# A change to a kernel

A Trainium2 kernel in Tile for eight cores. Each change is traced through the code before it is run; then its result is given, and at the end why.

## The inputs

From the reference program:

~~~python
D_MODEL = 1024
BATCH = 1
SEQ = 1024
DEPTH = 1
CHUNK = 64
N_META = 16
EPS = 1e-6
NEG = -1e30
ML_HEADS = 4
ML_DQK = 128
ML_DV = 256
ML_CONV = 4
GATE_CAP = 15.0
RT_HEADS = 4
RT_DQK = 128
RT_DV = 256
ROPE_BASE = 10000.0
D_MIX = ML_HEADS * ML_DV + RT_HEADS * RT_DV
COLUMN_SIZES = (
    ML_HEADS * ML_DQK,
    ML_HEADS * ML_DQK,
    ML_HEADS * ML_DV,
    ML_HEADS * ML_DV,
    ML_HEADS,
    ML_HEADS,
    RT_HEADS * RT_DQK,
    RT_HEADS * RT_DQK,
    RT_HEADS * RT_DV,
    RT_HEADS * RT_DV,
)
D_IN = sum(COLUMN_SIZES)
D_FF = 2816
FFN_CONV = 3
kernel_name = "hymba_mlstm_retention_convffn"
_drawn_inputs = setup_float32
def setup_float32(seed: int = 0) -> dict:
    key = jax.random.key(0)
    ks = jax.random.split(key, 20)
    f32 = jnp.float32
    nrm = lambda k, s, sc: jax.random.normal(k, s, f32) * sc
    return {
        "x": nrm(ks[0], (BATCH, SEQ, D_MODEL), 1.0),
        "meta_tokens": nrm(ks[1], (N_META, D_MODEL), 1.0),
        "norm_mix_g": 1.0 + nrm(ks[2], (DEPTH, D_MODEL), 0.02),
        "w_in": nrm(ks[3], (DEPTH, D_MODEL, D_IN), D_MODEL ** -0.5),
        "ml_conv_w": nrm(ks[4], (DEPTH, ML_CONV, 2 * ML_HEADS * ML_DQK), ML_CONV ** -0.5),
        "ml_b_i": nrm(ks[5], (DEPTH, ML_HEADS), 0.1),
        "ml_b_f": jnp.linspace(3.0, 6.0, ML_HEADS, dtype=f32)[None, :] + nrm(ks[6], (DEPTH, ML_HEADS), 0.1),
        "ml_norm_g": 1.0 + nrm(ks[7], (DEPTH, ML_HEADS * ML_DV), 0.02),
        "rt_norm_g": 1.0 + nrm(ks[8], (DEPTH, RT_HEADS * RT_DV), 0.02),
        "w_out": nrm(ks[9], (DEPTH, D_MIX, D_MODEL), D_MIX ** -0.5),
        "norm_ffn_g": 1.0 + nrm(ks[10], (DEPTH, D_MODEL), 0.02),
        "w_up": nrm(ks[11], (DEPTH, D_MODEL, D_FF), D_MODEL ** -0.5),
        "w_gate": nrm(ks[12], (DEPTH, D_MODEL, D_FF), D_MODEL ** -0.5),
        "ffn_conv_w": nrm(ks[13], (DEPTH, FFN_CONV, D_FF), FFN_CONV ** -0.5),
        "w_down": nrm(ks[14], (DEPTH, D_FF, D_MODEL), D_FF ** -0.5),
        "norm_final_g": 1.0 + nrm(ks[15], (D_MODEL,), 0.02),
    }
def setup_float32(seed=0):
    import zlib
    import numpy as np
    out = dict(_drawn_inputs(seed))
    spreads = {}
    factors = {'ml_b_i': 64.0,
     'ml_norm_g': 81.505,
     'rt_norm_g': 77.357,
     'norm_ffn_g': 12.533,
     'norm_final_g': 23.495}
    for name, (base, spread) in spreads.items():
        noise = np.random.default_rng([zlib.crc32(name.encode()), seed]).standard_normal(out[name].shape)
        drawn = base * np.exp(spread * noise) if base else spread * noise
        out[name] = __import__('jax').numpy.asarray(drawn.astype(out[name].dtype))
    for name, factor in factors.items():
        out[name] = (out[name] * factor).astype(out[name].dtype)
    return out
def setup_inputs():
    return {k: jnp.asarray(v).astype(jnp.bfloat16) for k, v in setup_float32(0).items()}
~~~

## The kernel

This version passes the check below. Parts that the changes do not touch are left out, as marked.

~~~python
import numpy as np
import ml_dtypes
import concourse.bass as bass
import concourse.tile as tile
from concourse import mybir
BF = mybir.dt.bfloat16
F32 = mybir.dt.float32
ACT = mybir.ActivationFunctionType
OP = mybir.AluOpType
AX = mybir.AxisListType
ALL = ("core_a", "core_b", "hbm")
GROUPS = [list(range(8))]
NEG = -1e30
EPS = 1e-6
T = 1040
def input_shard_spec():
    return {
        "w_up": (None, None, ALL),
        "w_gate": (None, None, ALL),
        "ffn_conv_w": (None, None, ALL),
    }
PC = {}
def _percore():
    cols = [("fe2", 1), ("oh", 8), ("c15f", 9), ("addli", 9), ("ftab", 9), ("nftab", 9), ("lgtab", 9), ("f", 1), ("f1", 1),
            ("fh", 1), ("f1h", 1), ("fe", 1), ("d3", 8)]
    n = 0
# ... lines 27 to 32 left out
    for c in range(8):
        f = 1.0 if c < 4 else 0.0
        h = c % 4
        def put(k, v):
            a, b = PC[k]
            tab[c, :, a:b] = v
# ... lines 39 to 52 left out
        put("fe", f * 1e-3)
        put("fe2", f * 1e-6)
        d3 = np.zeros(8)
        d3[3] = d3[7] = 1 - f
        put("d3", d3)
    return tab
def _rope():
    d = 128
    inv = (10000.0 ** (-np.arange(0, d, 2, dtype=np.float64) / d))
    pos = np.arange(T) + 48.0
    ang = pos[None, :] * inv[:, None]
    tab = np.zeros((2, 128, 2, T), np.float32)
    tab[0, :, 0, :] = 0.5
    tab[1, :, 0, :] = np.concatenate([np.cos(ang)] * 2, 0)
    tab[1, :, 1, :] = np.concatenate([np.sin(ang)] * 2, 0)
    return tab.astype(ml_dtypes.bfloat16)
def _cbf():
    ident = np.eye(128)
    P = np.zeros((128, 128))
# ... lines 72 to 75 left out
    E = np.zeros((128, 9, 128))
# ... lines 77 to 81 left out
def _cf32():
    tri = (np.arange(128)[:, None] <= np.arange(128)[None, :]).astype(np.float32)
    return np.concatenate([tri, np.eye(128), np.ones((128, 128))], 1).astype(np.float32)
def kernel(tc, ins, outs):
    nc = tc.nc
    out = outs[0]
    V, S, G, PE, SY = nc.vector, nc.scalar, nc.gpsimd, nc.tensor, nc.sync
    MM = PE.matmul
# ... lines 90 to 94 left out
    NPC = pctab.shape[2]
# ... lines 96 to 103 left out
    with contextlib.ExitStack() as es:
        cp = es.enter_context(tc.sbuf_pool(name="const", bufs=1))
        ep_cm = tc.sbuf_pool(name="early", bufs=1)
        ep = ep_cm.__enter__()
        wk_cm = tc.sbuf_pool(name="worke", bufs=2)
        wk = wk_cm.__enter__()
        pst = es.enter_context(tc.psum_pool(name="pst", bufs=1))
        pmm = es.enter_context(tc.psum_pool(name="pmm", bufs=3))
        pgp = es.enter_context(tc.psum_pool(name="pgp", bufs=1))
        pat = es.enter_context(tc.psum_pool(name="pat", bufs=3))
        misc = pgp.tile([128, 512], F32, name="misc")
        mpos = [0]
        def mcol(n):
            a = mpos[0]
            mpos[0] += n
            assert mpos[0] <= 512
            return misc[:, a:a + n]
        def ptp(shape, dt=BF):
            return pst.tile(shape, dt, name="tp", tag="tp")
        def pab(shape):
            return pat.tile(shape, BF, name="atb", tag="at")
        def pm(shape):
            return pmm.tile(shape, F32, name="mm", tag="mm")
        def pa(shape):
            return pat.tile(shape, F32, name="at", tag="at")
        xp_cm = tc.sbuf_pool(name="xp", bufs=1, side="right")
        xp = xp_cm.__enter__()
        xm = xp.tile([16, 1024], BF, name="xm")
        xb = [xp.tile([128, 1024], BF, name=f"xb{i}") for i in range(8)]
        wvo = ep.tile([128, 8, 512], BF, name="wvo")
        wqk = ep.tile([128, 8, 256], BF, name="wqk")
        wg = ep.tile([128, 8, 8], BF, name="wg")
        g1 = cp.tile([128, 8], BF, name="g1")
        cb = cp.tile([128, 1664], BF, name="cb")
        cf = cp.tile([128, 384], F32, name="cf")
        pc = cp.tile([128, NPC], F32, name="pc")
        rope = ep.tile([128, 2, T], BF, name="rope")
        vecs = cp.tile([64, 128], BF, name="vecs")
        b8 = cp.tile([128, 8], BF, name="b8")
# ... lines 143 to 146 left out
        S.dma_start(out=cb[:, 0:128], in_=d_cb[:, 0:128])
        SY.dma_start(out=xb[0][:], in_=x[0, 0:128, :])
        SY.dma_start(out=xb[1][:], in_=x[0, 128:256, :])
        S.dma_start(out=xm[:], in_=ins["meta_tokens"][:, :])
# ... lines 151 to 157 left out
        for i in range(5, 8):
            SY.dma_start(out=xb[i][:], in_=x[0, i * 128:(i + 1) * 128, :])
        G.dma_start(out=b8[:, 0:4], in_=ins["ml_b_i"][0:1, :].broadcast_to([128, 4]))
        G.dma_start(out=b8[:, 4:8], in_=ins["ml_b_f"][0:1, :].broadcast_to([128, 4]))
        SY.dma_start(out=vecs[0:4, :], in_=cw[0][:, bass.ds(head * 128, 128)])
        SY.dma_start(out=vecs[4:8, :], in_=cw[0][:, bass.ds(head * 128 + 512, 128)])
# ... lines 164 to 175 left out
        own = [cp.tile([66, 1024], BF, name=f"own{i}") for i in range(2)]
        for hf in range(2):
            SY.dma_start(out=own[hf][0:64, :], in_=x[0][bass.ds(pid * 64 + hf * 512, 64), :])
        SY.dma_start(out=own[0][64:66, :], in_=ins["meta_tokens"][14:16, :])
        wo = cp.tile([128, 16, 1024], BF, name="wo")
# ... lines 181 to 183 left out
        wu = cp.tile([128, 8, 704], BF, name="wu")
        SY.dma_start(out=wu[:, :, 0:352], in_=ins["w_up"][0].rearrange("(k p) n -> p k n", p=128))
        SY.dma_start(out=wu[:, :, 352:704], in_=ins["w_gate"][0].rearrange("(k p) n -> p k n", p=128))
        wd = cp.tile([128, 8, 3, 1024], BF, name="wd")
        wdr = ins["w_down"][0].rearrange("(c f) n -> f c n", c=8)
# ... lines 189 to 199 left out
        onesf = cf[:, 256:384]
        def pcc(k):
            a, b = PC[k]
            return pc[:, a:b]
        nhalf = cp.tile([128, 8], F32, name="nhalf")
        V.memset(nhalf[:], -0.5)
        lowc = cp.tile([9, 128], F32, name="lowc")
        V.memset(lowc[:], -3e38)
        lne = cp.tile([128, 2], F32, name="lne")
        V.memset(lne[:, 0:1], float(np.log(1e-6)))
        V.memset(lne[:, 1:2], 1.0)
        wgs = ep.tile([128, 8, 2], BF, name="wgs")
        def fold_g():
            V.tensor_tensor(wg[:], wg[:], g1[:].unsqueeze(2).broadcast_to([128, 8, 8]), OP.mult)
            wgt = ep.tile([128, 8, 8], F32, name="wgt")
            V.tensor_tensor(wgt[:], wg[:], pcc("oh")[:, None, :].broadcast_to([128, 8, 8]), OP.mult)
            with nc.allow_low_precision(reason="one-hot selection, a single non-zero term"):
              V.tensor_reduce(wgs[:], wgt[:].rearrange("p k (a b) -> p k a b", a=2), AX.X, OP.add)
        def fold_vo(h, eng, ks=range(8)):
            for k in ks:
                eng.tensor_scalar(wvo[:, k, h * 256:h * 256 + 256], wvo[:, k, h * 256:h * 256 + 256], g1[:, k:k + 1], None, OP.mult)
        def fold_qk():
            for k in range(8):
                V.tensor_scalar(wqk[:, k, :], wqk[:, k, :], g1[:, k:k + 1], None, OP.mult)
        vt = gn = dg = bsel = bi15 = None
        def params():
            nonlocal vt, gn, dg, bsel, bi15
            pv = pab([128, 64])
            PE.transpose(pv[:], vecs[:], ident[0:64, 0:64])
            vt = cp.tile([128, 64], F32, name="vt")
            V.tensor_copy(vt[:], pv[:])
            gn = cp.tile([128, 2], F32, name="gn")
            gtmp = cp.tile([128, 2], F32, name="gtmp")
            V.tensor_scalar(gtmp[:], vt[:, 34:36], pcc("f1"), None, OP.mult)
            V.scalar_tensor_tensor(gn[:], vt[:, 32:34], pcc("f"), gtmp[:], OP.mult, OP.add)
            weff = cp.tile([128, 8], F32, name="weff")
            V.scalar_tensor_tensor(weff[:], vt[:, 0:8], pcc("f"), pcc("d3"), OP.mult, OP.add)
            dg = cp.tile([128, 8, 128], BF, name="dg")
            for t in range(8):
                V.tensor_scalar(dg[:, t, :], ident, weff[:, t:t + 1], None, OP.mult)
        def bparams():
            nonlocal bsel, bi15
            bs8 = cp.tile([128, 8], F32, name="bs8")
            V.tensor_tensor(bs8[:], b8[:], pcc("oh"), OP.mult)
            bsel = cp.tile([128, 2], F32, name="bsel")
            V.tensor_reduce(bsel[:], bs8[:].rearrange("p (a b) -> p a b", a=2), AX.X, OP.add)
            bi15 = cp.tile([128, 1], F32, name="bi15")
            V.tensor_scalar(bi15[:], bsel[:, 0:1], 1.0 / 15.0, None, OP.mult)
        uT = ep.tile([128, 8, T], BF, name="uT")
        vaug = ep.tile([128, 9, 258], BF, name="vaug")
        gate = ep.tile([128, 9, 256], BF, name="gate")
        raw = ep.tile([128, 2, T + 3], BF, name="raw")
        qkT = ep.tile([128, 2, T], BF, name="qkT")
        qT = qkT[:, 0, :]
        kT = qkT[:, 1, :]
        V.memset(vaug[:, :, 256:258], 1.0)
        V.memset(raw[:, :, 0:3], 0.0)
        Cf = cp.tile([128, 257], F32, name="Cf")
        Cb = ep.tile([128, 8, 257], BF, name="Cb")
        def chunk_cols(c):
            return (0, 16) if c == 0 else (16 + (c - 1) * 128, 128)
        gpm = mcol(18).rearrange("p (c e) -> p c e", c=9)
        V.memset(gpm[:, 0, :], 0.0)
        fr = {}
        def front1(c):
            n = chunk_cols(c)[1]
            xin = xm if c == 0 else xb[c - 1]
            ss = wk.tile([128, 4], F32, name="ss", bufs=4)
            xn = wk.tile([128, 1024], BF, name="xn", bufs=3)
            fr[c] = (ss, xn, xin, n)
            S.activation(xn[:n], xin[:n], ACT.Square, accum_out=ss[:n, 0:1])
            V.tensor_scalar(ss[:n, 1:2], ss[:n, 0:1], 1.0 / 1024, EPS, OP.mult, OP.add)
            G.tensor_tensor(ss[:n, 2:3], ss[:n, 1:2], nhalf[:n, 0:1], OP.pow)
        def front2(c):
            ss, xn, xin, n = fr[c]
            V.tensor_scalar(xn[:n], xin[:n], ss[:n, 2:3], None, OP.mult)
            tp = pab([128, 8, 128])
            for k in range(8):
                PE.transpose(tp[:, k, 0:n], xn[:n, k * 128:(k + 1) * 128], ident[0:n, 0:n])
            fr[c] = (tp, n)
        def front3(c):
            tp, n = fr[c]
            c0 = chunk_cols(c)[0]
            if c >= 6:
                S.copy(uT[:, :, c0:c0 + n], tp[:, :, 0:n])
            else:
                V.tensor_copy(uT[:, :, c0:c0 + n], tp[:, :, 0:n])
        def gmm(c):
            c0, n = chunk_cols(c)
            for k in range(8):
                MM(gpm[:n, c, :], uT[:, k, c0:c0 + n], wgs[:, k, :], start=(k == 0), stop=(k == 7))
        vt_ = {}
        def vmm(c, first, last, pool):
            if first:
                vt_["v"] = (pool([128, 2, 256]), c)
            p, f = vt_["v"]
            c0, n = chunk_cols(c)
            for k in range(8):
                MM(p[:n, c - f, :], uT[:, k, c0:c0 + n], wvo[:, k, 0:256], start=(k == 0), stop=(k == 7))
            if last:
                S.copy(vaug[:n, f:c + 1, 0:256], p[:n, 0:c + 1 - f, :])
        def omm(c, first, last, pool):
# ... lines 302 to 307 left out
            if last:
                m = c + 1 - f
                th = wk.tile([128, 2, 256], F32, name="th", tag="th", bufs=2)
                S.activation(th[:n, 0:m], p[:n, 0:m, :], ACT.Tanh, scale=0.5)
                Z = wk.tile([128, 2, 256], BF, name="Z", bufs=1)
                S.activation(Z[:n, 0:m], p[:n, 0:m, :], ACT.Identity, scale=pcc("f1h")[:n], bias=pcc("fh")[:n])
                S.activation(th[:n, 0:m], th[:n, 0:m], ACT.Copy, bias=1.0)
                G.tensor_tensor(gate[:n, f:c + 1, :], th[:n, 0:m], Z[:n, 0:m], OP.mult)
        def qk(c0, n):
            p = pm([128, 2, 256])
            for w in range(2):
                if w:
# ... lines 320 to 323 left out
            yield
            a = pm([128, 2, 256])
            b = pm([128, 2, 256])
            for w in range(2):
                for t in range(4):
# ... lines 329 to 331 left out
            th = wk.tile([128, 2, 256], F32, name="thq", tag="th", bufs=2)
            S.activation(th[:, :, 0:n], a[:, :, 0:n], ACT.Tanh, scale=0.5)
            X = wk.tile([128, 2, 256], BF, name="X", bufs=1)
            V.scalar_tensor_tensor(X[:, :, 0:n], th[:, :, 0:n], pcc("fh"), rope[:, 0:1, c0:c0 + n].broadcast_to([128, 2, n]), OP.mult, OP.add)
            V.tensor_tensor(X[:, :, 0:n], a[:, :, 0:n], X[:, :, 0:n], OP.mult)
            r2 = wk.tile([128, 2, 256], BF, name="r2", bufs=1)
            V.tensor_tensor(r2[:, :, 0:n], b[:, :, 0:n], rope[:, 1:2, c0:c0 + n].broadcast_to([128, 2, n]), OP.mult)
            V.tensor_tensor(qkT[:, :, c0:c0 + n], X[:, :, 0:n], r2[:, :, 0:n], OP.add)
        def gates(gs):
            n = 9
            GB = wk.tile([128, 64], F32, name="GB", bufs=1)
            V.memset(GB[:], 0.0)
            gw = wk.tile([128, 6, 9], F32, name="gw", bufs=1)
            t1, LI, z, az, m0, lz = [gw[:, i, :] for i in range(6)]
            V.tensor_scalar(z, gpm[:, :, 1], bsel[:, 1:2], None, OP.add)
            V.scalar_tensor_tensor(az, z, -1.0, z, OP.mult, OP.min)
            S.activation(lz, az, ACT.Exp)
            S.activation(t1, gpm[:, :, 0], ACT.Tanh, scale=1.0 / 15, bias=bi15[:])
            V.scalar_tensor_tensor(m0, z, 0.0, pcc("ftab"), OP.min, OP.mult)
            V.tensor_tensor(m0, m0, pcc("lgtab"), OP.add)
            S.activation(lz, lz, ACT.Ln, bias=lne[:, 1:2])
            V.tensor_tensor(lz, lz, pcc("nftab"), OP.mult)
            V.tensor_tensor(LI, t1, pcc("c15f"), OP.mult)
            V.tensor_tensor(LI, LI, pcc("addli"), OP.add)
            yield
            pB = mcol(9)
            MM(pB, tri, m0, start=True, stop=False)
            MM(pB, tri, lz, start=False, stop=True)
            pr2 = mcol(9)
            MM(pr2[0:1], onesf[:, 0:1], m0, start=True, stop=False)
            MM(pr2[0:1], onesf[:, 0:1], lz, start=False, stop=True)
            V.tensor_tensor(GB[:, 0:9], LI, pB, OP.subtract)
            Bc = wk.tile([128, 9], F32, name="Bc", bufs=1)
            yield
            pT = mcol(128)
            PE.transpose(pT[0:64], GB[:], identf)
            V.tensor_copy(Bc[:], pB)
            M = wk.tile([9, 128], F32, name="M", bufs=1)
            V.tensor_tensor_scan(M[:], pT[0:9], lowc[:], -3e38, OP.max, OP.max)
            yield
            pr = mcol(9)
            MM(pr[0:1], M[:, 127:128], identf[0:9, 0:9], start=True, stop=True)
            mr = wk.tile([1, 64], F32, name="mr", bufs=1)
            V.memset(mr[:], 0.0)
            V.memset(mr[:, 0:1], NEG)
            prs = wk.tile([1, 32], F32, name="prs", bufs=1)
            V.tensor_copy(prs[:, 16:25], pr2[0:1])
            V.tensor_copy(prs[:, 0:9], pr[0:1])
            V.tensor_tensor_scan(mr[:, 1:10], prs[:, 0:9], prs[:, 16:25], NEG, OP.max, OP.add)
            V.tensor_tensor(mr[:, 16:25], mr[:, 0:9], prs[:, 0:9], OP.max)
            V.tensor_tensor(mr[:, 32:41], mr[:, 0:9], mr[:, 16:25], OP.subtract)
            yield
            pcol = mcol(1)
            MM(pcol[0:9], mr[:, 0:9], onesf[0:1, 0:1], start=True, stop=True)
            pbc = mcol(48)
            MM(pbc, onesf[0:1, :], mr[:, 0:48], start=True, stop=True)
            mpc = wk.tile([9, 1], F32, name="mpc", bufs=1)
            V.tensor_copy(mpc[:], pcol[0:9])
            nmu = wk.tile([9, 128], F32, name="nmu", bufs=1)
            Rs = wk.tile([128, 128], BF, name="Rs", bufs=1)
            V.memset(Rs[:], 0.0)
            V.tensor_scalar(nmu[:], M[:], mpc[:], -1.0, OP.max, OP.mult)
            V.tensor_scalar(Rs[0:9, :], M[:], mpc[:], -1.0, OP.max, OP.mult)
            rr = wk.tile([9, 128], F32, name="rr", bufs=1)
            V.tensor_tensor(rr[:], nmu[:], Rs[0:9, :], OP.subtract)
            mid = wk.tile([9, 128], BF, name="mid", bufs=1)
# ... lines 398 to 400 left out
            bc = wk.tile([128, 48], F32, name="bc", bufs=1)
            V.tensor_copy(bc[:], pbc)
            yield
            pmc = mcol(9)
            PE.transpose(pmc, nmu[:], identf[0:9, 0:9])
            gx = wk.tile([128, 5, 9], F32, name="gx", bufs=1)
            Gs, wc, dec, enm, mc = [gx[:, i, :] for i in range(5)]
            V.tensor_scalar(Gs, GB[:, 0:9], float(np.log(128.0 ** -0.5)), None, OP.add)
            V.tensor_tensor(wc, Gs, bc[:, 16:25], OP.subtract)
            S.activation(wc, wc, ACT.Exp)
            S.activation(dec, bc[:, 32:41], ACT.Exp)
            V.tensor_tensor(mc, pmc, Bc[:], OP.subtract)
            S.activation(enm, mc, ACT.Exp, scale=2.0, bias=lne[:, 0:1])
            gs.extend([Rs, Gs, bc, enm, wc, dec])
            yield
        snd = [cp.tile([128, 8, 2, 66], BF, name="sndA"), cp.tile([128, 8, 2, 64], BF, name="sndB")]
        def attn0(gs):
            Rs, Gs, bc, enm, wc, dec = gs
            D = mcol(16)[0:16]
            MM(D, Eh[:, 0, 0:16], Rs[:, 0:16], start=True, stop=False)
            MM(D, ident[:, 0:16], maskb[:, 0:16], start=False, stop=True)
            W = wk.tile([16, 16], BF, name="W0", bufs=1)
            S.activation(W[:], D, ACT.Exp, bias=Gs[0:16, 0:1])
            s = mcol(16)[0:16]
            MM(s, kT[:, 0:16], qT[:, 0:16], start=True, stop=True)
            sT = wk.tile([16, 16], BF, name="sT0", bufs=1)
            V.tensor_tensor(sT[:], s, W[:], OP.mult)
            tk = ptp([128, 8, 128])
            PE.transpose(tk[0:16, 0, :], kT[:, 0:16], ident)
            kw = wk.tile([16, 128], BF, name="kw0", bufs=1)
            V.tensor_scalar(kw[:], tk[0:16, 0, :], wc[0:16, 0:1], None, OP.mult)
            yield
            Z = pa([128, 256])
            dn = mcol(2)
            MM(Z[:], kw[:], vaug[0:16, 0, 0:256], start=True, stop=True)
            MM(dn[:, 0:1], kw[:], vaug[0:16, 0, 256:257], start=True, stop=True)
            MM(dn[0:16, 1:2], sT[:], vaug[0:16, 0, 256:257], start=True, stop=True)
            V.tensor_copy(Cf[:, 0:256], Z[:])
            V.tensor_copy(Cf[:, 256:257], dn[:, 0:1])
            S.copy(Cb[:, 0, :], Cf[:])
            H = pa([16, 256])
            MM(H[:], sT[:], vaug[0:16, 0, 0:256], start=True, stop=True)
            st = wk.tile([16, 6], F32, name="st0", bufs=1)
            V.bn_stats(st[:], H[:])
            mv = wk.tile([16, 2], F32, name="mv0", bufs=1)
            V.bn_aggr(mv[:], st[:])
            ad = wk.tile([16, 4], F32, name="ad0", bufs=1)
            V.tensor_copy(ad[:, 3:4], dn[0:16, 1:2])
            V.scalar_tensor_tensor(ad[:, 0:1], ad[:, 3:4], pcc("fe2")[0:16], ad[:, 3:4], OP.mult, OP.mult)
            V.scalar_tensor_tensor(ad[:, 1:2], ad[:, 0:1], enm[0:16, 0:1], mv[:, 1:2], OP.max, OP.add)
            G.tensor_tensor(ad[:, 2:3], ad[:, 1:2], nhalf[0:16, 0:1], OP.pow)
            y = wk.tile([16, 256], BF, name="y0", bufs=1)
            V.tensor_scalar(y[:], H[:], mv[:, 0:1], ad[:, 2:3], OP.subtract, OP.mult)
            V.tensor_tensor(y[:], y[:], gate[0:16, 0, :], OP.mult)
            yield
            tk = ptp([128, 8, 128])
            for t in range(2):
                PE.transpose(tk[:, 1 + t, 0:16], y[:, t * 128:(t + 1) * 128], ident[0:16, 0:16])
            for t in range(2):
                V.tensor_scalar(snd[0][:, :, t, 0:2], tk[:, 1 + t:2 + t, 14:16].broadcast_to([128, 8, 2]), gn[:, t:t + 1], None, OP.mult)
        def attn(hf, gs):
            Rs, Gs, bc, enm, wc, dec = gs
            cs = halves[hf]
            f = cs[0]
# ... lines 465 to 469 left out
            W = wk.tile([128, 4, 128], BF, name="W", bufs=1)
# ... lines 471 to 475 left out
            E = wk.tile([128, 4, 128], BF, name="E", bufs=1)
# ... lines 477 to 483 left out
            kw = wk.tile([128, 4, 128], BF, name="kw", bufs=1)
            V.tensor_tensor(kw[:, 0:nk], tk[:, 0:nk], wc[:, f:f + nk].unsqueeze(2).broadcast_to([128, nk, 128]), OP.mult)
            s = pa([128, 4, 128])
            for j in range(4):
# ... lines 488 to 492 left out
            yield
            dnu = mcol(4)
            for j in range(nk):
                MM(dnu[:, j:j + 1], kw[:, j, :], vaug[:, cs[j], 256:257], start=True, stop=True)
            dns = wk.tile([128, 8], F32, name="dns", bufs=1)
            V.tensor_copy(dns[:, 0:nk], dnu[:, 0:nk])
            for jp in range(2):
                U = pa([128, 2, 256])
# ... lines 501 to 505 left out
                    MM(U[:, jj, :], kw[:, j, :], vaug[:, c, 0:256], start=True, stop=True)
                for jj in range(2):
                    j = jp * 2 + jj
                    c = cs[j]
                    if c == 8:
                        continue
                    V.scalar_tensor_tensor(Cf[:, 0:256], Cf[:, 0:256], dec[:, c:c + 1], U[:, jj, :], OP.mult, OP.add)
                    V.scalar_tensor_tensor(Cf[:, 256:257], Cf[:, 256:257], dec[:, c:c + 1], dns[:, j:j + 1], OP.mult, OP.add)
                    S.copy(Cb[:, c, :], Cf[:])
                yield
            dnh = mcol(4)
            st = wk.tile([128, 4, 6], F32, name="st", bufs=1)
            mv = wk.tile([128, 4, 2], F32, name="mv", bufs=1)
            ad = wk.tile([128, 4, 4], F32, name="ad", bufs=1)
            y = wk.tile([128, 4, 256], BF, name="y", bufs=1)
            sd = snd[hf]
            o = 2 if hf == 0 else 0
            Hs = []
            for jp in range(2):
                H = pa([128, 2, 256])
                p0 = jp * 2
                p1 = p0 + 2
                for jj in range(2):
                    j = p0 + jj
                    c = cs[j]
                    MM(H[:, jj, :], sT[:, j, :], vaug[:, c, 0:256], start=True, stop=False)
                    MM(H[:, jj, :], qd[:, j, :], Cb[:, c - 1, 0:256], start=False, stop=True)
                    if jj:
                        for i in (p0, p0 + 1):
                            ci = cs[i]
                            MM(dnh[:, i:i + 1], sT[:, i, :], vaug[:, ci, 256:257], start=True, stop=False)
                            MM(dnh[:, i:i + 1], qd[:, i, :], Cb[:, ci - 1, 256:257], start=False, stop=True)
                    V.bn_stats(st[:, j, :], H[:, jj, :])
                    V.bn_aggr(mv[:, j, :], st[:, j, :])
                    if jj == 0:
                        yield
                V.tensor_copy(dns[:, 4 + p0:4 + p1], dnh[:, p0:p1])
                V.scalar_tensor_tensor(ad[:, 0, p0:p1], dns[:, 4 + p0:4 + p1], pcc("fe2"), dns[:, 4 + p0:4 + p1], OP.mult, OP.mult)
                V.tensor_tensor(ad[:, 1, p0:p1], ad[:, 0, p0:p1], enm[:, f + p0:f + p1], OP.max)
                V.tensor_tensor(ad[:, 1, p0:p1], ad[:, 1, p0:p1], mv[:, p0:p1, 1], OP.add)
                G.tensor_tensor(ad[:, 2, p0:p1], ad[:, 1, p0:p1], nhalf[:, 0:2], OP.pow)
                Hs.append(H)
                if jp == 0:
                    yield
            for jp in range(2):
                p0 = jp * 2
                p1 = p0 + 2
                H = Hs[jp]
                V.scalar_tensor_tensor(ad[:, 3, p0:p1], mv[:, p0:p1, 0], -1.0, ad[:, 2, p0:p1], OP.mult, OP.mult)
                V.tensor_scalar(y[:, p0, :], H[:, 0, :], mv[:, p0, 0:1], ad[:, 2, p0:p0 + 1], OP.subtract, OP.mult)
                S.activation(y[:, p0 + 1, :], H[:, 1, :], ACT.Identity, bias=ad[:, 3, p0 + 1:p1], scale=ad[:, 2, p0 + 1:p1])
                V.tensor_tensor(y[:, p0:p1, :], y[:, p0:p1, :], gate[:, f + p0:f + p1, :], OP.mult)
            yield
            for jp in range(2):
                p0 = jp * 2
                th = ptp([128, 2, 2, 128])
                for jj in range(2):
                    for t in range(2):
                        PE.transpose(th[:, t, jj, :], y[:, p0 + jj, t * 128:(t + 1) * 128], ident)
                s0 = p0 * 2
                V.tensor_scalar(sd[:, s0:s0 + 4, 0, o:o + 64], th[:, 0].rearrange("p j (a b) -> p (j a) b", a=2), gn[:, 0:1], None, OP.mult)
                S.activation(sd[:, s0:s0 + 4, 1, o:o + 64], th[:, 1].rearrange("p j (a b) -> p (j a) b", a=2), ACT.Copy, scale=gn[:, 1:2])
                if jp == 0:
# ... lines 569 to 571 left out
        rh = [cp.tile([128, 8, 2, 66], BF, name="rhA"), cp.tile([128, 8, 2, 64], BF, name="rhB")]
        def xchg(dst, src, pat, a2a=True):
            with tc.collective(replica_groups=GROUPS, shared_outs=[dst], sems=1) as cc:
                (rv,) = cc.sems
                if a2a:
                    inc = cc.remote_dma_broadcast_einops(dst, src, remote_sem=rv, rearrange=pat)
                else:
                    inc = cc.remote_dma_broadcast_einops(dst, src, remote_sem=rv, repeat=pat)
                cc.wait_inc(rv, inc, acquire=[dst])
        halves = [[1, 2, 3, 4], [5, 6, 7, 8]]
        pieces = [[(0, 16), (16, 256), (272, 256)], [(528, 256), (784, 256)]]
        def send(hf):
            xchg(rh[hf][:].rearrange("p r t n -> p r (t n)"), snd[hf][:].rearrange("p r t n -> p r (t n)"), "R p S f -> S p R f")
        L = [1, 2, 0, 3, 4, 5, 6, 7, 8]
        with tc.manual_schedule(engines={mybir.EngineType.DVE, mybir.EngineType.Activation, mybir.EngineType.PE}):
            for i in range(11):
# ... lines 588 to 602 left out
                if i == 9:
                    fold_vo(0, V, range(4, 8))
                    vmm(1, True, False, pm)
                if i == 10:
                    vmm(2, False, True, pm)
        xp_cm.__exit__(None, None, None)
        lp1 = es.enter_context(tc.sbuf_pool(name="late1", bufs=1, side="right", reuse_waits="tile"))
        h1 = [lp1.tile([128, 8, 66], F32, name="h1A"), lp1.tile([128, 8, 64], F32, name="h1B")]
        us = [lp1.tile([128, 8, 64], BF, name=f"us{i}") for i in range(2)]
        uh = lp1.tile([128, 8, 2], BF, name="uh")
        sqt = lp1
        sml = [lp1.tile([66, 72], F32, name=f"sml{i}") for i in range(2)]
        ua = [lp1.tile([128, 8, 8, 64], BF, name="ua0")]
        def rstd_mm(sq, n, hf):
            pss = mcol(1)
            for k in range(8):
                MM(pss[0:n], sq[:, k, 0:n], onesb[:, 0:1], start=(k == 0), stop=(k == 7))
            rc = sml[hf][:, 68:70]
            V.tensor_scalar(rc[0:n, 0:1], pss[0:n], 1.0 / 1024, EPS, OP.mult, OP.add)
            G.tensor_tensor(rc[0:n, 1:2], rc[0:n, 0:1], nhalf[0:n, 0:1], OP.pow)
            return rc
        def mix(hf):
            n = 66 if hf == 0 else 64
            no = n - 64
            xo = pmm.tile([128, 8, 66], BF, name="xo", tag="mm")
            for k in range(8):
                PE.transpose(xo[:, k, 0:n], own[hf][0:n, k * 128:(k + 1) * 128], ident[0:n, 0:n])
            h = h1[hf]
            if no:
                S.copy(h[:, :, 2:66], xo[:, :, 0:64])
                V.tensor_copy(h[:, :, 0:2], xo[:, :, 64:66])
            else:
                S.copy(h[:], xo[:, :, 0:64])
            yield
            for b in range(2):
                p = pm([128, 4, 66])
                for m in range(4):
                    if m:
                        yield
                    nt = b * 4 + m
                    for kt in range(16):
                        MM(p[:, m, 0:n], wo[:, kt, nt * 128:(nt + 1) * 128], rh[hf][:, kt // 2, kt % 2, :], start=(kt == 0), stop=(kt == 15))
                V.tensor_tensor(h[:, b * 4:b * 4 + 4, :], h[:, b * 4:b * 4 + 4, :], p[:, :, 0:n], OP.add)
                if b == 0:
                    yield
            sq = sqt.tile([128, 8, 66], BF, name="sq", tag="sq")
            S.activation(sq[:, :, 0:n], h[:], ACT.Square)
            hg = sqt.tile([128, 8, 66], F32, name="hg", tag="hg")
            V.tensor_tensor(hg[:, :, 0:n], h[:], vt[:, 16:24].unsqueeze(2).broadcast_to([128, 8, n]), OP.mult)
            yield
            rc = rstd_mm(sq, n, hf)
            yield
            dgr = sml[hf]
            V.tensor_scalar(dgr[0:n, 0:n], identf[0:n, 0:n], rc[0:n, 1:2], None, OP.mult)
            pb = mcol(66)
            MM(pb[:, 0:n], onesf[0:n, :], dgr[0:n, 0:n], start=True, stop=True)
            V.tensor_tensor(us[hf][:], hg[:, :, no:n], pb[:, None, no:n].broadcast_to([128, 8, 64]), OP.mult)
            if no:
                V.tensor_tensor(uh[:], hg[:, :, 0:2], pb[:, None, 0:2].broadcast_to([128, 8, 2]), OP.mult)
            xchg(ua[hf][:].rearrange("p r k n -> p r (k n)"), us[hf][:].rearrange("p k n -> p (k n)"), "R p f -> S p R f", a2a=False)
            yield
        man = tc.manual_schedule(engines={mybir.EngineType.PE})
        man.__enter__()
        gs = []
        gg = gates(gs)
        n_ = next
        n_(gg)
        params()
        fold_qk()
        fold_vo(1, G)
        qs = [qk(*p) for p in pieces[0]]
        qb = [qk(*p) for p in pieces[1]]
        vmm(3, True, False, pm)
        vmm(4, False, True, pm)
        n_(qs[0])
        n_(qs[0])
        n_(gg)
        vmm(0, True, True, pm)
        n_(qs[1])
        n_(gg)
# ... lines 683 to 693 left out
        A = attn(0, gs)
        n_(A)
        omm(0, True, True, pm)
        omm(1, True, False, pm)
        n_(A)
        n_(a0)
        omm(2, False, True, pm)
        n_(A)
        omm(3, True, False, pm)
        n_(A)
        omm(4, False, True, pm)
        vmm(5, True, False, pm)
        n_(A)
        vmm(6, False, True, pm)
        n_(A)
        vmm(7, True, False, pm)
        n_(A)
        vmm(8, False, True, pm)
        n_(A)
        n_(qb[0])
        n_(a0, None)
        n_(A)
        n_(qb[0])
        n_(A)
        n_(qb[1])
        n_(qb[1])
        n_(qb[0], None)
        m0 = mix(0)
        n_(m0)
        B = attn(1, gs)
        n_(B)
        for _ in range(2):
            n_(m0)
        n_(qb[1], None)
        for _ in range(6):
            n_(m0)
        omm(5, True, False, pm)
        n_(m0)
        n_(B)
        omm(6, False, True, pm)
        n_(m0)
        n_(B)
        omm(7, True, False, pm)
        n_(B)
        omm(8, False, True, pm)
        n_(B)
        n_(B)
        n_(B)
        m1 = mix(1)
        n_(m1)
        n_(B)
        n_(B)
        n_(B)
        wk_cm.__exit__(None, None, None)
        ep_cm.__exit__(None, None, None)
        lp = es.enter_context(tc.sbuf_pool(name="late", bufs=1, reuse_waits="tile"))
        ua.append(lp.tile([128, 8, 8, 64], BF, name="ua1"))
        upS = lp.tile([128, 3, 2 + 1024], BF, name="upS")
        asd = [lp.tile([128, 8, 3, 64], BF, name=f"asd{i}") for i in range(2)]
        ard = [lp.tile([128, 8, 3, 64], BF, name=f"ard{i}") for i in range(2)]
        wk = es.enter_context(tc.sbuf_pool(name="workl", bufs=2, reuse_waits="tile"))
        def ffn(hf):
            if True:
                V.memset(asd[hf][96:128, :, 2, :], 0.0)
            for m in range(3):
                r = 128 if m < 2 else 96
                if hf == 0:
                    ph = mcol(2)
                    for k in range(8):
                        MM(ph[0:r], wu[:, k, m * 128:m * 128 + r], uh[:, k, :], start=(k == 0), stop=(k == 7))
                    V.tensor_copy(upS[0:r, m, 0:2], ph[0:r])
                yield
                p = pm([128, 512])
                for k in range(8):
                    if k == 4:
                        yield
                    MM(p[0:r], wu[:, k, m * 128:m * 128 + r], ua[hf][:, :, k, :], start=(k == 0), stop=(k == 7))
                o = hf * 512
                S.copy(upS[0:r, m, 2 + o:514 + o], p[0:r])
                yield
                pg = pm([128, 512])
                for k in range(8):
                    if k == 4:
                        yield
                    MM(pg[0:r], wu[:, k, 352 + m * 128:352 + m * 128 + r], ua[hf][:, :, k, :], start=(k == 0), stop=(k == 7))
                def cw_(t):
                    i = 36 + t * 2 + m if m < 2 else 42 + t
                    return vt[0:r, i:i + 1]
                a0 = wk.tile([128, 512], F32, name="a0")
                V.tensor_scalar(a0[0:r], upS[0:r, m, o:o + 512], cw_(0), None, OP.mult)
                a1 = wk.tile([128, 512], F32, name="a1")
                V.scalar_tensor_tensor(a1[0:r], upS[0:r, m, o + 1:o + 513], cw_(1), a0[0:r], OP.mult, OP.add)
                a2 = wk.tile([128, 512], F32, name="a2")
                V.scalar_tensor_tensor(a2[0:r], upS[0:r, m, o + 2:o + 514], cw_(2), a1[0:r], OP.mult, OP.add)
                th = wk.tile([128, 512], F32, name="thf")
                S.activation(th[0:r], a2[0:r], ACT.Tanh, scale=0.5)
                sl = wk.tile([128, 512], F32, name="sl")
                V.scalar_tensor_tensor(sl[0:r], th[0:r], 1.0, a2[0:r], OP.add, OP.mult)
                V.scalar_tensor_tensor(asd[hf][0:r, :, m, :], sl[0:r].rearrange("p (s n) -> p s n", s=8), 0.5,
                                       pg[0:r].rearrange("p (s n) -> p s n", s=8), OP.mult, OP.mult)
            xchg(ard[hf][:].rearrange("p r t n -> p r (t n)"), asd[hf][:].rearrange("p r t n -> p r (t n)"), "R p S f -> S p R f")
        yo = [lp.tile([128, 512], BF, name=f"yo{i}") for i in range(2)]
        ya = [lp.tile([128, 8, 512], BF, name=f"ya{i}") for i in range(2)]
        def down(hf):
            no = 2 if hf == 0 else 0
            p = pm([128, 8, 64])
            for nt in range(8):
                i = 0
                if nt == 2:
                    yield
                for t in range(3):
                    r = 128 if t < 2 else 96
                    for c in range(8):
                        MM(p[:, nt, :], wd[0:r, c, t, nt * 128:(nt + 1) * 128], ard[hf][0:r, c, t, :], start=(i == 0), stop=(i == 23))
                        i += 1
            y = wk.tile([128, 8, 64], F32, name="yf", bufs=1)
            V.tensor_tensor(y[:], h1[hf][:, :, no:no + 64], p[:], OP.add)
            sq = sqt.tile([128, 8, 66], BF, name="sq", tag="sq")
            S.activation(sq[:, :, 0:64], y[:], ACT.Square)
            yg = wk.tile([128, 4, 2, 64], F32, name="yg", bufs=1)
            V.tensor_tensor(yg[:].rearrange("p k s n -> p s k n"), y[:].rearrange("p (s k) n -> p s k n", s=2),
                            vt[:, 24:32].rearrange("p (s k) -> p s k", s=2).unsqueeze(3).broadcast_to([128, 2, 4, 64]), OP.mult)
            yield
            pss = mcol(1)
            for sh in range(2):
                for k in range(8):
                    MM(pss[sh * 64:(sh + 1) * 64], sq[:, k, 0:64], onesb[:, 0:1], start=(k == 0), stop=(k == 7))
            rc = lp.tile([128, 2], F32, name=f"rc{hf}")
            V.tensor_scalar(rc[:, 0:1], pss, 1.0 / 1024, EPS, OP.mult, OP.add)
            G.tensor_tensor(rc[:, 1:2], rc[:, 0:1], nhalf[:, 0:1], OP.pow)
            q = pm([128, 4, 128])
            for k in range(4):
                PE.transpose(q[:, k, :], yg[:, k, :, :], identf)
            S.activation(yo[hf][:, 0:256], q[:, 0:2, :], ACT.Copy, scale=rc[:, 1:2])
            V.tensor_scalar(yo[hf][:, 256:512], q[:, 2:4, :], rc[:, 1:2], None, OP.mult)
            xchg(ya[hf][:], yo[hf][:], "R p f -> S p R f", a2a=False)
            for sh in range(2):
                (SY, S)[sh].dma_start(out=out[0, hf * 512:(hf + 1) * 512, sh * 512:(sh + 1) * 512].rearrange("(r p) f -> p r f", p=64), in_=ya[hf][sh * 64:(sh + 1) * 64])
            yield
        f0 = ffn(0)
        for _ in range(4):
            n_(f0)
        for _ in range(8):
            n_(m1)
        n_(f0)
        n_(m1)
        n_(f0)
        n_(m1)
        for _ in f0:
            pass
        for _ in ffn(1):
            pass
        d0 = down(0)
        d1 = down(1)
        n_(d0)
        n_(d0)
# ... lines 850 to 855 left out
~~~

## The check

Each version is built for the chip and then run in the instruction-level simulator with its race detector on. The run must end, and the outputs must be finite and agree with the reference within bounds. A version can fail by a data race, a semaphore race, a deadlock, NaN or inf, wrong values, a read of memory that it has not written, or a refusal by the build. The simulator fills memory that was never written with NaN and refuses most reads of bytes that still belong to an earlier tile. Tile gives a tile its slot at its first write; tiles of one tag take their slots in the order in which the code first writes them, while other ready work may be reordered; a deadlock over slots is found when the kernel is built.

## Change 1, to the kernel above

~~~diff
--- before.py
+++ after.py
@@ -265,7 +265,7 @@
             n = chunk_cols(c)[1]
             xin = xm if c == 0 else xb[c - 1]
             ss = wk.tile([128, 4], F32, name="ss", bufs=4)
-            xn = wk.tile([128, 1024], BF, name="xn", bufs=3)
+            xn = wk.tile([128, 1024], BF, name="xn", bufs=2)
             fr[c] = (ss, xn, xin, n)
             S.activation(xn[:n], xin[:n], ACT.Square, accum_out=ss[:n, 0:1])
             V.tensor_scalar(ss[:n, 1:2], ss[:n, 0:1], 1.0 / 1024, EPS, OP.mult, OP.add)
@@ -413,6 +413,7 @@
             S.activation(enm, mc, ACT.Exp, scale=2.0, bias=lne[:, 0:1])
             gs.extend([Rs, Gs, bc, enm, wc, dec])
             yield
+        yy = [wk.tile([128, 4, 256], BF, name="yA", bufs=1), cp.tile([128, 4, 256], BF, name="yB")]
         snd = [cp.tile([128, 8, 2, 66], BF, name="sndA"), cp.tile([128, 8, 2, 64], BF, name="sndB")]
         def attn0(gs):
             Rs, Gs, bc, enm, wc, dec = gs
@@ -517,7 +518,7 @@
             st = wk.tile([128, 4, 6], F32, name="st", bufs=1)
             mv = wk.tile([128, 4, 2], F32, name="mv", bufs=1)
             ad = wk.tile([128, 4, 4], F32, name="ad", bufs=1)
-            y = wk.tile([128, 4, 256], BF, name="y", bufs=1)
+            y = yy[hf]
             sd = snd[hf]
             o = 2 if hf == 0 else 0
             Hs = []
@@ -539,19 +540,19 @@
                     V.bn_aggr(mv[:, j, :], st[:, j, :])
                     if jj == 0:
                         yield
-                V.tensor_copy(dns[:, 4 + p0:4 + p1], dnh[:, p0:p1])
-                V.scalar_tensor_tensor(ad[:, 0, p0:p1], dns[:, 4 + p0:4 + p1], pcc("fe2"), dns[:, 4 + p0:4 + p1], OP.mult, OP.mult)
-                V.tensor_tensor(ad[:, 1, p0:p1], ad[:, 0, p0:p1], enm[:, f + p0:f + p1], OP.max)
-                V.tensor_tensor(ad[:, 1, p0:p1], ad[:, 1, p0:p1], mv[:, p0:p1, 1], OP.add)
-                G.tensor_tensor(ad[:, 2, p0:p1], ad[:, 1, p0:p1], nhalf[:, 0:2], OP.pow)
                 Hs.append(H)
                 if jp == 0:
                     yield
+            V.tensor_copy(dns[:, 4:8], dnh)
+            V.scalar_tensor_tensor(ad[:, 0, :], dns[:, 4:8], pcc("fe2"), dns[:, 4:8], OP.mult, OP.mult)
+            V.tensor_tensor(ad[:, 1, :], ad[:, 0, :], enm[:, f:f + 4], OP.max)
+            V.tensor_tensor(ad[:, 1, :], ad[:, 1, :], mv[:, :, 1], OP.add)
+            G.tensor_tensor(ad[:, 2, :], ad[:, 1, :], nhalf[:, 0:4], OP.pow)
+            V.scalar_tensor_tensor(ad[:, 3, :], mv[:, :, 0], -1.0, ad[:, 2, :], OP.mult, OP.mult)
             for jp in range(2):
                 p0 = jp * 2
                 p1 = p0 + 2
                 H = Hs[jp]
-                V.scalar_tensor_tensor(ad[:, 3, p0:p1], mv[:, p0:p1, 0], -1.0, ad[:, 2, p0:p1], OP.mult, OP.mult)
                 V.tensor_scalar(y[:, p0, :], H[:, 0, :], mv[:, p0, 0:1], ad[:, 2, p0:p0 + 1], OP.subtract, OP.mult)
                 S.activation(y[:, p0 + 1, :], H[:, 1, :], ACT.Identity, bias=ad[:, 3, p0 + 1:p1], scale=ad[:, 2, p0 + 1:p1])
                 V.tensor_tensor(y[:, p0:p1, :], y[:, p0:p1, :], gate[:, f + p0:f + p1, :], OP.mult)
@@ -644,17 +645,16 @@
                         MM(p[:, m, 0:n], wo[:, kt, nt * 128:(nt + 1) * 128], rh[hf][:, kt // 2, kt % 2, :], start=(kt == 0), stop=(kt == 15))
                 V.tensor_tensor(h[:, b * 4:b * 4 + 4, :], h[:, b * 4:b * 4 + 4, :], p[:, :, 0:n], OP.add)
                 if b == 0:
-                    yield
-            sq = sqt.tile([128, 8, 66], BF, name="sq", tag="sq")
-            S.activation(sq[:, :, 0:n], h[:], ACT.Square)
-            hg = sqt.tile([128, 8, 66], F32, name="hg", tag="hg")
-            V.tensor_tensor(hg[:, :, 0:n], h[:], vt[:, 16:24].unsqueeze(2).broadcast_to([128, 8, n]), OP.mult)
-            yield
+                    sq = sqt.tile([128, 8, 66], BF, name="sq", tag="sq")
+                    hg = sqt.tile([128, 8, 66], F32, name="hg", tag="hg")
+                S.activation(sq[:, b * 4:b * 4 + 4, 0:n], h[:, b * 4:b * 4 + 4, :], ACT.Square)
+                V.tensor_tensor(hg[:, b * 4:b * 4 + 4, 0:n], h[:, b * 4:b * 4 + 4, :], vt[:, 16 + b * 4:20 + b * 4].unsqueeze(2).broadcast_to([128, 4, n]), OP.mult)
+                yield
             rc = rstd_mm(sq, n, hf)
             yield
             dgr = sml[hf]
             V.tensor_scalar(dgr[0:n, 0:n], identf[0:n, 0:n], rc[0:n, 1:2], None, OP.mult)
-            pb = mcol(66)
+            pb = pm([128, 66])
             MM(pb[:, 0:n], onesf[0:n, :], dgr[0:n, 0:n], start=True, stop=True)
             V.tensor_tensor(us[hf][:], hg[:, :, no:n], pb[:, None, no:n].broadcast_to([128, 8, 64]), OP.mult)
             if no:
@@ -711,12 +711,12 @@
         vmm(8, False, True, pm)
         n_(A)
         n_(qb[0])
+        n_(qb[0])
         n_(a0, None)
-        n_(A)
-        n_(qb[0])
-        n_(A)
         n_(qb[1])
+        n_(A)
         n_(qb[1])
+        n_(A)
         n_(qb[0], None)
         m0 = mix(0)
         n_(m0)
@@ -742,32 +742,31 @@
         m1 = mix(1)
         n_(m1)
         n_(B)
-        n_(B)
-        n_(B)
         wk_cm.__exit__(None, None, None)
         ep_cm.__exit__(None, None, None)
         lp = es.enter_context(tc.sbuf_pool(name="late", bufs=1, reuse_waits="tile"))
         ua.append(lp.tile([128, 8, 8, 64], BF, name="ua1"))
+        wk = es.enter_context(tc.sbuf_pool(name="workl", bufs=2, reuse_waits="tile"))
         upS = lp.tile([128, 3, 2 + 1024], BF, name="upS")
-        asd = [lp.tile([128, 8, 3, 64], BF, name=f"asd{i}") for i in range(2)]
+        asd = [lp.tile([128, 8, 3, 64], BF, name="asd0"), lp.tile([128, 8, 3, 64], BF, name="asd1")]
+        for hf in range(2):
+            V.memset(asd[hf][96:128, :, 2, :], 0.0)
         ard = [lp.tile([128, 8, 3, 64], BF, name=f"ard{i}") for i in range(2)]
-        wk = es.enter_context(tc.sbuf_pool(name="workl", bufs=2, reuse_waits="tile"))
         def ffn(hf):
-            if True:
-                V.memset(asd[hf][96:128, :, 2, :], 0.0)
             for m in range(3):
                 r = 128 if m < 2 else 96
+                if m or hf:
+                    yield
+                p = pm([128, 512])
+                for k in range(8):
+                    if k == 4:
+                        yield
+                    MM(p[0:r], wu[:, k, m * 128:m * 128 + r], ua[hf][:, :, k, :], start=(k == 0), stop=(k == 7))
                 if hf == 0:
                     ph = mcol(2)
                     for k in range(8):
                         MM(ph[0:r], wu[:, k, m * 128:m * 128 + r], uh[:, k, :], start=(k == 0), stop=(k == 7))
                     V.tensor_copy(upS[0:r, m, 0:2], ph[0:r])
-                yield
-                p = pm([128, 512])
-                for k in range(8):
-                    if k == 4:
-                        yield
-                    MM(p[0:r], wu[:, k, m * 128:m * 128 + r], ua[hf][:, :, k, :], start=(k == 0), stop=(k == 7))
                 o = hf * 512
                 S.copy(upS[0:r, m, 2 + o:514 + o], p[0:r])
                 yield
@@ -776,6 +775,8 @@
                     if k == 4:
                         yield
                     MM(pg[0:r], wu[:, k, 352 + m * 128:352 + m * 128 + r], ua[hf][:, :, k, :], start=(k == 0), stop=(k == 7))
+                if hf == 0 and m == 0:
+                    yield
                 def cw_(t):
                     i = 36 + t * 2 + m if m < 2 else 42 + t
                     return vt[0:r, i:i + 1]
@@ -792,6 +793,11 @@
                 V.scalar_tensor_tensor(asd[hf][0:r, :, m, :], sl[0:r].rearrange("p (s n) -> p s n", s=8), 0.5,
                                        pg[0:r].rearrange("p (s n) -> p s n", s=8), OP.mult, OP.mult)
             xchg(ard[hf][:].rearrange("p r t n -> p r (t n)"), asd[hf][:].rearrange("p r t n -> p r (t n)"), "R p S f -> S p R f")
+        f0 = ffn(0)
+        for _ in range(4):
+            n_(f0)
+        n_(B)
+        n_(B)
         yo = [lp.tile([128, 512], BF, name=f"yo{i}") for i in range(2)]
         ya = [lp.tile([128, 8, 512], BF, name=f"ya{i}") for i in range(2)]
         def down(hf):
@@ -830,9 +836,9 @@
             for sh in range(2):
                 (SY, S)[sh].dma_start(out=out[0, hf * 512:(hf + 1) * 512, sh * 512:(sh + 1) * 512].rearrange("(r p) f -> p r f", p=64), in_=ya[hf][sh * 64:(sh + 1) * 64])
             yield
-        f0 = ffn(0)
-        for _ in range(4):
-            n_(f0)
+        n_(f0)
+        n_(f0)
+        n_(f0)
         for _ in range(8):
             n_(m1)
         n_(f0)
~~~

### Trace

1. The hunks in order.
   - `xn` goes from `bufs=3` to `bufs=2` in `worke`.
   - `yy` is new: `yA` in `worke` and `yB` in `const`, 4·256·2 = 2048 B each.
   - `attn` takes `y = yy[hf]`. The statistics tail moves from two-column to four-column work after the `jp` loop, touching `dns`, `ad`, `mv`, `enm`, `nhalf`.
   - `mix` does `sq` and `hg` per half. `pb` leaves `misc` for tag `mm`.
   - The calls of `A`, `qb[0]`, `qb[1]` are reordered.
   - Two `n_(B)` move past the exit of `worke` and `early`. `workl` opens earlier.
   - The `asd` memsets move out of `ffn`. `ph` moves after `p`, and the yields change.
   - `f0` starts earlier: four calls before the last two of `B`, then three more after `down` is defined.

2. `xn` with two slots. `front1(c)` first writes `xn`, and the transposes in `front2(c)` read it last. With `front2` one trip behind `front1`, the slot that trip i needs was last read at trip i-1, which is earlier in code. A lag of two with `front1` placed first would need a third slot, and with DVE, Activation and PE in manual order that would be a cycle. The loop body that sets the lag is left out. The visible `range(11)` over nine chunks and three stages fits lags 0, 1, 2, so `front2` is one behind. Nothing printed shows a cycle; this remains a limited risk.

3. Does `B` still touch released tiles after `wk_cm.__exit__` and `ep_cm.__exit__`? `A` is called ten times without a default, and so is `B` in the old code. The printed `attn` has a yield after the scores, two in the `U` loop, one at `jj == 0` for each `jp`, one at the end of `jp == 0`, and one after normalising: seven. Three more lie in left-out lines. The left-out lines after `if jp == 0:` in the last loop sit behind the normalise yield; two yields there (one for `jp == 0`, one at the end) and one before the score yield would make ten.

4. On that count, call 8 ends at the yield after `V.tensor_tensor(y[:, p0:p1, :], ... gate ...)`. New calls of `B` before the exit: one at creation, one after each of `omm(5)`, `omm(6)`, `omm(7)`, three after `omm(8)`, one after `n_(m1)`: eight. So the reads of `gate`, `ad`, `mv`, `enm`, `sT`, `qd`, `Cb` are all issued before the pools close.

5. Calls 9 and 10 run `PE.transpose(th[:, t, jj, :], y[:, p0 + jj, ...], ident)` and the two writes of `sd`. For `hf = 1`, `y` is `yB` in `const`; `ident` is in `cb`, `gn` and `snd` are in `const`, `th` is in `pst`. None lies in a released pool, and no `wk.tile` is made there, so the rebound name `wk` does no harm. `yB` is fully written at call 8: p0 and p0+1 for both `jp`. The move of `y` to `const` is what closes this. `yA` is read by `A` only, whose tenth call comes before the exit.

6. The merged statistics. `dnh` is `mcol(4)`, an access pattern, copied whole into `dns[:, 4:8]`. Its columns 0:2 are written at `jp = 0, jj = 1`, columns 2:4 at `jp = 1, jj = 1`, both earlier. Later `start=True` groups in `misc` clear bits, not data, as the Trainium skill's PSUM page states, so columns 0:2 survive. `ad[:, 0, :]` is four wide; `enm[:, f:f + 4]` is 1:5 or 5:9 of nine; `nhalf[:, 0:4]` is inside eight columns. `mv[:, :, 0]` and `mv[:, :, 1]` are complete after four `bn_aggr`. The Pool `pow` has only SBUF operands. `ad[:, 3, :]` is ready before the `S.activation` bias. Values match the old ones.

7. Do both `H` tiles held now starve tag `at`? `Hs` already kept both until normalising, and three slots serve two `H`. The `U` tiles are finished earlier in code. No extra holder appears.

8. `mix`. For b = 0 the tiles are made, and `h[:, 0:4, :]` is squared after its add; for b = 1 columns 4:8 follow. `vt[:, 16 + b * 4:20 + b * 4]` gives 16:20 and 20:24. All eight k of `sq` and `hg` up to n are written before `rstd_mm`. Yields stay at 11: one, four for each b, one after `rstd_mm`, one at the end. `m0` gets 1+2+6+1+1 = 11 calls. `m1` gets 1+8+1+1 = 11. `m1` first writes the single `sq` slot after `m0` has finished.

9. `pb` in tag `mm`, three slots. For `m0` call 11, `omm(6, False, True, pm)` has just evacuated its tile. For `m1` call 11, `f0` has passed the pg evacuation of m = 1 and yielded before the next `p`. `V.tensor_tensor(us...)` reads `hg` from SBUF and only `pb` from PSUM, which is legal. `misc` loses 132 columns, so its assert cannot be worsened by this.

10. `A` and `qb` reorder. New order: `qb[0]`, `qb[0]`, `a0`, `qb[1]`, `A`, `qb[1]`, `A`, `qb[0]`. `a0` ends before `A` call 9, so `snd[0]` columns 0:2 are written before the send and the single `tp` slot alternates in code order. `qb` tiles of tag `mm`: one `p` per piece, whose copies to `raw` are left out; at most two are open, then `a` and `b`.

11. `f0` calls. For m = 0: yield at k = 4 (1), after `S.copy` (2), at k = 4 of `pg` (3), the new yield (4). Then `B` 9 and 10 run with `pg` alone held. Call 5 does the elementwise work and stops at `if m or hf`; 6 and 7 do `p` and `ph` of m = 1. During the eight `m1` calls nothing of `f0` is held, so `mm` has room.

12. Can PE hang? Its order puts `f0` m = 0, which needs `ua[0]`, before the transposes that lead to `send(1)`. `ua[0]` comes from `m0` call 11, which precedes it on every core and does not need `send(1)`. No cycle across cores. `m1` calls 2 onward read `rh[1]` after `B` 10.

13. `asd` and `upS`. The memset covers partitions 96:128 of t = 2 for both halves before any `xchg`; `ffn` writes 0:96 there, disjoint. `ph` still writes `upS[0:r, m, 0:2]` before `a0` reads columns 0:512. `reuse_waits="tile"` makes first writes wait for old tiles, whose last users were all issued earlier.

14. Space: `const` +2048 B, `worke` −2048 B (`xn`) with `yA` in place of `y`, so the early peak is level. The late pools total about 70 KB (about 45 KB in `late`, 24 KB in `workl`), against a freed area of about 55 KB of `early` plus roughly 20 KB of `worke`.

15. Weighing. No step reached a fault. The riskiest access is the read of `y` by `B` after `worke` closes; `cp.tile([128, 4, 256], BF, name="yB")` closes it. The remaining doubt is the unseen front loop against two `xn` slots and the unseen yields of `attn`. The forecast is a pass.

Verdict before the run: it passes the check (chance of passing: 83 in 100).

### Result

The version passed the check.

## Why change 1 passed

A near version deadlocked:

~~~text
concourse.bass_interp.DeadlockException: Deadlock detected!
Core 0, ins I-1357, BassTilePoolBoundary (release boundary of pool worke) from kernel.py::743 deadlocked waiting for instruction I-1403, InstMatmult from kernel.py::536 to complete in instruction I-1357
Core 0, ins I-1357, BassTilePoolBoundary (release boundary of pool worke) from kernel.py::743 deadlocked waiting for instruction I-1404, InstMatmult from kernel.py::537 to complete in instruction I-1357
Core 0, ins I-1357, BassTilePoolBoundary (release boundary of pool worke) from kernel.py::743 deadlocked waiting for instruction I-1405, InstMatmult from kernel.py::536 to complete in instruction I-1357
[cut]
~~~

From that version to this one:

~~~diff
--- before.py
+++ after.py
@@ -266,5 +266,5 @@
             xin = xm if c == 0 else xb[c - 1]
             ss = wk.tile([128, 4], F32, name="ss", bufs=4)
-            xn = wk.tile([128, 1024], BF, name="xn", bufs=3)
+            xn = wk.tile([128, 1024], BF, name="xn", bufs=2)
             fr[c] = (ss, xn, xin, n)
             S.activation(xn[:n], xin[:n], ACT.Square, accum_out=ss[:n, 0:1])
@@ -414,4 +414,5 @@
             gs.extend([Rs, Gs, bc, enm, wc, dec])
             yield
+        yy = [wk.tile([128, 4, 256], BF, name="yA", bufs=1), cp.tile([128, 4, 256], BF, name="yB")]
         snd = [cp.tile([128, 8, 2, 66], BF, name="sndA"), cp.tile([128, 8, 2, 64], BF, name="sndB")]
         def attn0(gs):
@@ -518,5 +519,5 @@
             mv = wk.tile([128, 4, 2], F32, name="mv", bufs=1)
             ad = wk.tile([128, 4, 4], F32, name="ad", bufs=1)
-            y = cp.tile([128, 4, 256], BF, name="y", tag="y")
+            y = yy[hf]
             sd = snd[hf]
             o = 2 if hf == 0 else 0
@@ -741,4 +742,5 @@
         m1 = mix(1)
         n_(m1)
+        n_(B)
         wk_cm.__exit__(None, None, None)
         ep_cm.__exit__(None, None, None)
@@ -797,5 +799,4 @@
         n_(B)
         n_(B)
-        n_(B)
         yo = [lp.tile([128, 512], BF, name=f"yo{i}") for i in range(2)]
         ya = [lp.tile([128, 8, 512], BF, name=f"ya{i}") for i in range(2)]
~~~

The risk was `B` running on past `wk_cm.__exit__(None, None, None)`. `attn` holds `ad`, `mv` and `dns` from `worke` and reads `gate` and `Cb` from `early`; the lines that make `sT` and `qd` are left out, but the message ties the matmuls that read them to `worke`.

In this version the eighth `n_(B)` stands after `n_(m1)` and before the exit. That call issues the last H and `dnh` matmuls, the `ad` tail and the normalising. Calls 9 and 10 are left with `y`, `ident`, `gn`, `snd` and, for the send, `rh[1]`, all in `const` (`yB`, `cb`, `rhB`), and `th` in PSUM.

The near version put that call after the exits and after four `f0` calls. Its message says that the boundary, I-1357, waits for I-1403 to I-1405, raised by the two `dnh` lines, `MM(dnh[:, i:i + 1], sT[:, i, :], ...)` and its `qd` partner. These are reads of pool tiles issued after the pool's release.

The rule comes from the message: the release boundary waits for every user of the pool's tiles, so a user that waits in turn for work on a tile of a later pool on the freed space can close a cycle if it is issued after the exit. What held those matmuls behind the boundary is not named. PE's manual order alone does not explain it, since the `f0` matmuls in front of them touch no tile of `late`. A likely edge is the bank of `misc`: `dnh` shares it with `ph`, Tile serialises two engines on one bank, and the earlier `V.tensor_copy(upS[0:r, m, 0:2], ph[0:r])` writes `upS`, a tile of `late`, which takes space that the closed pools give up.

`y` already lay in `const` there, so moving `y` alone did not suffice. In the old kernel all ten calls of `B` preceded the exit.

On a chip. No chip run of this version is shown, and a pass in the simulator leaves that open.

The trace in hindsight. Steps 4 and 5 decided it: eight calls of `B` before the exit, and only `const` and PSUM operands afterwards. One clause is too wide: step 13 puts the `asd` memsets before any `xchg`, but `m0` call 11 has issued the `xchg` of `ua[0]` by then; the clause holds for the exchanges that send `asd`.

Recounted: ten calls of `A` and of `B`, seven printed yields in `attn`, eleven `mix` calls per half, four `f0` calls up to the new yield of m = 0 (the fifth does its elementwise work), about 45 KB in `late` and 24 KB in `workl`.

Step 2 rested on the left-out front loop, and steps 3 and 4 on three guessed yields. The near message supports that guess, since it finds `dnh` matmuls still to come after the seventh call. Step 10 left the `raw` copies unseen, and step 13's reading of `reuse_waits` was a guess. The pass settles that two `xn` slots do not deadlock and that space suffices.

To carry over. When a generator's remaining calls are moved past a pool's exit, count its yields and list every tile that the late calls touch; a late call that touches a tile of a closed pool and also waits for work on a tile of a later pool on the freed space can close a cycle, because the release boundary waits for all users of the pool's tiles.
